# A change to a kernel

A Trainium2 kernel in Tile. Each change is traced through the code before it is run; then its result is given, and at the end why.

## The inputs

From the reference program:

~~~python
D_MODEL = 1024
BATCH = 1
SEQ = 512
DEPTH = 2
DEC_BATCH = 8
DEC_SEQ = 4
PAST_LEN = 1024
PAGE_SIZE = 128
N_MIXERS = 2
N_HGRN = (DEPTH + 1) // 2
N_DSA = DEPTH // 2
MEM_WIDTH = D_MODEL // 4
TOK_WIDTH = D_MODEL - MEM_WIDTH
MEM_HEADS = 4
MEM_HD = MEM_WIDTH // MEM_HEADS
N_MEM = 256
HGRN_DK = 128
HGRN_HEADS = TOK_WIDTH // HGRN_DK
HGRN_CHUNK = 32
HEAD_DIM = 128
N_Q_HEADS = TOK_WIDTH // HEAD_DIM
N_KV_HEADS = 2
IDX_HEADS = 8
IDX_DIM = 64
TOPK_MAX = 256
Q_BLOCK = 128
ROPE_THETA = 10000.0
D_FF = 2816
CONV_W = 3
EPS = 1e-6
HGRN_COLS = 4 * TOK_WIDTH + MEM_WIDTH
DSA_SIZES = (N_Q_HEADS * HEAD_DIM, N_KV_HEADS * HEAD_DIM, N_KV_HEADS * HEAD_DIM,
             IDX_HEADS * IDX_DIM, IDX_DIM, IDX_HEADS)
DSA_COLS = sum(DSA_SIZES) + MEM_WIDTH
kernel_name = 'hgrn2_dsa_memory_hybrid_step'
~~~

The reference program's inputs, by name, type and shape:

~~~text
x_prompt: float32 [1, 512, 1024]
x_sample: float32 [8, 4, 1024]
cache_k: float32 [1, 80, 128, 2, 128]
cache_v: float32 [1, 80, 128, 2, 128]
cache_idx_k: float32 [1, 80, 128, 64]
cache_mem_k: float32 [2, 8, 256, 4, 64]
cache_mem_v: float32 [2, 8, 256, 4, 64]
state_hgrn: float32 [1, 8, 6, 128, 128]
state_ffn_conv: float32 [2, 8, 2, 2816]
page_table: int32 [8, 8]
mem_prompt: float32 [1, 256, 1024]
norm_mix: float32 [2, 1024]
norm_ffn: float32 [2, 1024]
w_in_hgrn: float32 [1, 1024, 3328]
hgrn_lb_logits: float32 [2, 768]
hgrn_out_norm: float32 [1, 128]
w_in_dsa: float32 [1, 1024, 2120]
dsa_q_norm: float32 [1, 128]
dsa_k_norm: float32 [1, 128]
idx_k_norm: float32 [1, 64]
w_mem_kv: float32 [2, 1024, 512]
mem_q_norm: float32 [2, 64]
mem_k_norm: float32 [2, 64]
w_out: float32 [2, 1024, 1024]
w_ffn_gate: float32 [2, 1024, 2816]
w_ffn_up: float32 [2, 1024, 2816]
ffn_conv_w: float32 [2, 3, 2816]
ffn_conv_b: float32 [2, 2816]
w_ffn_down: float32 [2, 2816, 1024]
~~~

## The kernel

This version passes the check below. Parts that the changes do not touch are left out, as marked.

~~~python
import numpy as np
from contextlib import ExitStack
import concourse.bass as bass
import concourse.tile as tile
from concourse import mybir
F32 = mybir.dt.float32
F32R = mybir.dt.float32r
BF16 = mybir.dt.bfloat16
I32 = mybir.dt.int32
AF = mybir.ActivationFunctionType
ALU = mybir.AluOpType
AX = mybir.AxisListType
D = 1024
NS, NP = 32, 512
NT = NS + NP
HT = NT // 2
# ... lines 17 to 21 left out
TOK = 768
# ... lines 23 to 28 left out
class Pack:
    def __init__(self):
        self.parts, self.at, self.n = [], {}, 0
    def add(self, name, a):
        a = np.asarray(a)
        a = a.reshape(a.shape[0], -1)
        if a.shape[0] < 128:
            a = np.concatenate([a, np.zeros((128 - a.shape[0], a.shape[1]), a.dtype)])
        self.at[name] = (self.n, a.shape[1])
        self.parts.append(a)
        self.n += a.shape[1]
    def array(self):
        return np.ascontiguousarray(np.concatenate(self.parts, 1))
def feat(v):
    v = np.asarray(v)
    return np.moveaxis(v.reshape(v.shape[:-1] + (-1, 128)), -1, 0)
def unit_fm(w):
    return [w.reshape(8, 128, 128).transpose(1, 0, 2).reshape(128, 1024)]
def unit_tm(w, kt):
    n = w.shape[1]
    return [a.transpose(1, 0, 2).reshape(128, 1024) for a in w.reshape(8 // kt, kt, 128, n)]
def units_down(w, half):
    b = [w[(half * HF + f) * 128:(half * HF + f + 1) * 128, d * 128:(d + 1) * 128]
         for d in range(8) for f in range(HF)]
    return [np.stack(b[i:i + 8], 1).reshape(128, 1024) for i in range(0, len(b), 8)]
IQ_PERM = np.concatenate([np.concatenate([np.arange(32) + 64 * (2 * j + e) + 32 * half
                                          for half in range(2) for e in range(2)]) for j in range(4)])
def weight_units(i, order):
    cols = lambda w, a, n=128: w[:, a:a + n]
    wh, wd = i["w_in_hgrn"][0], i["w_in_dsa"][0]
    ik = np.concatenate([wd[:, 1792:1864], np.zeros((D, 56), wd.dtype)], 1)
    wiq = wd[:, 1280:1792][:, IQ_PERM]
    make = {
# ... lines 62 to 68 stand in the diff
        "ik": lambda: unit_fm(ik),
        "iq": lambda j: unit_fm(cols(wiq, 128 * j)),
        "dtm": lambda c: unit_tm(cols(wd, c, 256), 4),
        "dfm": lambda c: unit_fm(cols(wd, c)),
        "mq": lambda l: unit_tm(cols((wh, wd)[l], (4 * TOK, 1864)[l], 256), 4),
    }
    return np.stack([u for name, *args in order for u in make[name](*args)])
def params(i):
    p = Pack()
    p.add("g_mix", feat(i["norm_mix"]))
    p.add("g_mq", np.concatenate([np.asarray(i["mem_q_norm"])] * 2, 1).T)
    p.add("lbl", feat(i["hgrn_lb_logits"]))
    p.add("g_out", feat(i["hgrn_out_norm"]))
    p.add("g_ffn", feat(i["norm_ffn"]))
# ... lines 83 to 85 left out
    rep = lambda a: np.broadcast_to(np.asarray(a).reshape(1, -1), (128, np.asarray(a).size))
# ... lines 87 to 96 left out
def constants():
# ... lines 98 to 107 left out
    c.add("nbias", nb.reshape(32, 4, 8).transpose(1, 0, 2).reshape(128, 8))
# ... lines 109 to 127 left out
    c.add("steps", np.broadcast_to(steps.reshape(1, -1), (128, steps.size)).view(f))
# ... lines 129 to 131 left out
    m = np.ones((128, NT), f)
    m[:, 0:NS:TS] = 0
    m[:, NS::32] = 0
    tb.append(m)
    pos = positions()
    co, si = angles(64, pos)
    tb.append(np.concatenate([co, co], 1).T)
    tb.append(np.concatenate([si, -si], 1).T)
    co, si = angles(32, pos)
    tb.append(np.concatenate([co] * 4, 1).T)
    tb.append(np.concatenate([si, si, -si, -si], 1).T)
    tables = np.ascontiguousarray(np.stack(tb, 1))
    tp = np.zeros((128, 5), f)
    for j in range(4):
        tp[:, j] = 128 * j + np.arange(128)
    tp[:, 4] = PAST + np.arange(128) % 4
    co, si = angles(64, tp.reshape(-1))
    co, si = co.reshape(128, 5, 64), si.reshape(128, 5, 64)
    ci, sj = angles(32, tp.reshape(-1))
    ci, sj = ci.reshape(128, 5, 32), sj.reshape(128, 5, 32)
    ttab = np.zeros((128, 2, NT), f)
    q, i = np.concatenate([co, si], 2), np.concatenate([ci, sj], 2)
# ... lines 154 to 159 stand in the diff
    LAT = dict(pe=0.2, act=0.14, dve=0.13, pool=0.1)
    ROOM = dict(s=55, m=16, row=4, b=4)
    def __init__(self, plan=None):
        self.plan = plan
        self.uses, self.demand, self.pool, self.born, self.dies, self.held = {}, {}, {}, {}, {}, {}
        self.left, self.live = {}, dict.fromkeys(self.ROOM, 0)
        self.banks = [0.0] * self.ROOM["b"]
        self.t = dict(pe=0.0, dve=0.0, act=0.0, pool=0.0, sp=0.0, dma=0.0)
        self.ready, self.read, self.floor, self.rings = {}, {}, {}, {}
        self.gen = None
        self.table, self.psum, self.mine = None, set(), {}
        self.strict = 2
    def alloc(self, tag, name, tensor):
# ... lines 173 to 181 left out
        if self.plan is not None:
# ... lines 183 to 187 left out
    def use(self, names):
        for n in names:
            if n in self.pool:
# ... lines 191 to 193 left out
                if n in self.left:
                    self.left[n] -= 1
                    if self.left[n] == 0:
                        self.live[tag] -= 1
                        if tag == "b":
                            self.banks.append(self.read.get(tensor, 0.0))
    def holds(self):
        ev = {}
        for name, (key, step) in self.born.items():
            d = self.dies.get(name)
            ev.setdefault(key, []).append((step, d[1] if d and d[0] == key else None))
        out = {}
        for key, tiles in ev.items():
            last = max(max(a, b or 0) for a, b in tiles)
            live = [sum(a <= n and (b is None or b > n) for a, b in tiles) for n in range(last + 1)]
            peak = [sum(a <= n and (b is None or b >= n) for a, b in tiles) for n in range(last + 1)]
            out[key] = [(max(peak[n + 1:], default=live[n]) - live[n], live[n] - live[last], live[n]) for n in range(last + 1)]
        return out
    def takes(self, x, ahead):
        h = self.plan.held.get(x.key, [(0, 0, 0)])
        return h[min(x.steps + ahead, len(h) - 1)][0]
    def safe(self, gens, g=None):
        if not self.plan.held:
            self.plan.held = self.plan.holds()
        free = self.ROOM["s"] - self.live["s"] - (g is None)
        if g is not None:
# ... lines 220 to 222 left out
        for x in gens:
            n = x.steps + (x is g)
            h = self.plan.held.get(x.key)
            if h and n < len(h) and (n or g is not None and x.pri <= g.pri and self.strict > 1):
                todo.append((h[n][0] + sum(self.takes(y, y is g) for y in x.on), h[n][1]))
# ... lines 228 to 232 left out
    def room(self, g, gens):
        if self.plan is None:
            return 0.0
        d = self.plan.demand.get((g.key, g.steps + 1))
        if d is None:
            return 0.0
        if any(d[t] and self.live[t] + d[t] > self.ROOM[t] for t in d):
            return 1e9
        if self.strict > 0 and d["s"]:
            if self.live["s"] + d["s"] > self.ROOM["s"] - (g.margin if g.steps <= 1 and self.strict > 1 else 0) or not self.safe(gens, g):
# ... lines 243 to 245 left out
    def ring(self, tag, n, name):
# ... lines 247 to 249 left out
        r.append(name)
    def free(self, tag, n):
# ... lines 252 to 254 left out
        return max(self.read.get(r[-n], 0.0), self.ready.get(r[-n], 0.0))
    def go(self, eng, cost, ins, outs):
        s = self.t[eng]
        for n in ins:
            s = max(s, self.ready.get(n, 0.0))
        for n in outs:
            s = max(s, self.floor.get(n, 0.0))
        if eng == "dve":
            for n in outs:
# ... lines 264 to 268 left out
        for n in outs:
            self.ready[n] = e
            if eng == "dve":
                self.mine[n] = e
        if self.gen is not None:
            self.gen.t = max(self.gen.t, e)
class Engine:
    def __init__(self, eng, name, model, cost):
        self._e, self._n, self._m, self._c = eng, name, model, cost
    def __getattr__(self, name):
        f = getattr(self._e, name)
        def call(*args, **kw):
            aps = [(k, v) for k, v in [*enumerate(args), *kw.items()] if isinstance(v, bass.AP)]
            out_keys = ("out", "accum_out") if "out" in kw else (0, "accum_out")
            outs = [v.tensor.name for k, v in aps if k in out_keys]
            ins = [v.tensor.name for k, v in aps if k not in out_keys]
            self._c(self._n, self._m, name, args, kw, ins, outs)
            self._m.use(ins + outs)
# ... lines 287 to 293 left out
def cost(eng, model, name, args, kw, ins, outs):
    out = args[0] if args else kw["out"]
    n = size(out)
    if name in ("dma_start", "indirect_dma_start"):
        m = model
        at = m.t["pe"] if eng != "sp" or outs[0] not in m.floor else 0.0
        m.t[eng] = t = max(m.t[eng], at, m.floor.get(outs[0], 0.0)) + (1.1 if name[0] == "i" else 0.06)
        m.t["dma"] = max(m.t["dma"], t) + n * out.shape[0] * 4 / 200e3
        m.ready[outs[0]] = m.t["dma"] + 2.0
        if m.gen is not None:
# ... lines 304 to 308 left out
    psum = any(v.tensor.name in model.psum for v in aps)
# ... lines 310 to 327 left out
    elif eng == "act":
        c = 0.051 + n * 0.8333 / 1000 + (0 if psum else 0.043) + (0.093 * columns if n > 1 else 0)
        func = args[2]
        table = {AF.Exp: 1, AF.Ln: 1, AF.Silu: 2, AF.Tanh: 2}.get(func, model.table)
        if table != model.table:
            c += 1.3
            model.table = table
# ... lines 335 to 340 left out
    model.go(eng, c, ins, outs)
class Gen:
    def __init__(self, it, after, key, pri, margin):
        self.it, self.after, self.key, self.pri, self.margin = it, after, key, pri, margin
        self.t, self.need, self.done, self.steps, self.on = 0.0, [], False, 0, []
class Pump:
    def __init__(self, model):
        self.m, self.gens, self.dv, self.names = model, [], [], {}
    def make(self, it, after=None, pri=0, margin=0):
        name = (self.m.gen.key + "_" if self.m.gen else "") + it.__name__
        self.names[name] = n = self.names.get(name, 0) + 1
        return Gen(it, after, f"{name}{n}", pri, margin)
    def add(self, it, after=None, pri=5, margin=0):
        g = self.make(it, after, pri, margin)
        self.gens.append(g)
        self.gens.sort(key=lambda g: g.pri)
        return g
    def add_dve(self, it):
        g = self.make(it)
        self.dv.append(g)
        return g
    def ready(self, g):
        if g.after is not None and not g.after.done:
            return 1e9
        t = self.m.room(g, self.gens)
        if g.need is None:
            t = max(t, g.t)
        else:
            for n in g.need:
# ... lines 370 to 372 left out
                else:
                    t = max(t, self.m.ready.get(n.tensor.name, 1e9))
        return t
    def step(self, g, q):
# ... lines 377 to 380 left out
        except StopIteration:
            g.done = True
            q.remove(g)
        self.m.gen = None
    def ahead(self):
        while self.dv and self.m.t["dve"] <= self.m.t["pe"] + 1.0:
            self.step(self.dv[0], self.dv)
    def one(self):
        now = self.m.t["pe"] + 0.05
        for g in self.gens:
            if self.ready(g) <= now:
                self.step(g, self.gens)
                return True
        return False
    def next(self):
        return min([self.ready(g) for g in self.gens], default=1e9)
    def run(self, *need):
        while True:
            self.ahead()
            while self.one():
                self.ahead()
            t = max([self.m.floor.get(n.tensor.name, 0.0) if n.tensor.name[0] == "a" else
                     self.m.ready.get(n.tensor.name, 0.0) for n in need], default=0.0)
# ... lines 404 to 409 left out
    def idle(self):
        r = self.next()
        while r >= 1e9 and self.m.strict and not self.dv:
            self.m.strict -= 1
            r = self.next()
        found = r < 1e9 or bool(self.dv)
        if found:
            if self.dv and self.m.t["dve"] < r:
                self.step(self.dv[0], self.dv)
            else:
                self.m.t["pe"] = max(self.m.t["pe"], r)
                self.one()
        self.m.strict = 2
        return found
    def finish(self, g):
        while not g.done:
            self.ahead()
            if not self.one():
                assert self.idle(), self.state()
    def state(self):
        return "stuck", self.m.live, [(g.key, g.steps) for g in self.gens], sorted(
            n for n, k in self.m.left.items() if k and n[:2] != "m_")
    def space(self, tag):
        m = self.m
        while m.plan is not None and (m.live[tag] >= m.ROOM[tag] - (m.MAIN if tag == "s" else 0) or
                                      tag == "s" and not m.safe(self.gens)):
            self.ahead()
            if not self.one() and not self.idle():
                assert m.live[tag] < m.ROOM[tag], self.state()
                break
    def drain(self):
        while self.gens:
            self.finish(self.gens[0])
def program(ctx, tc, a, pat, cat_, order, plan):
    nc = tc.nc
    PSUM = bass.MemoryType.PSUM
    model = Model(plan)
    V, S, T = (Engine(e, n, model, cost) for e, n in ((nc.vector, "dve"), (nc.scalar, "act"), (nc.tensor, "pe")))
    G, Q = Engine(nc.gpsimd, "pool", model, cost), Engine(nc.sync, "sp", model, cost)
    cp = ctx.enter_context(tc.tile_pool(name="cp", bufs=1))
# ... lines 450 to 456 left out
    pump = Pump(model)
    uid = {}
    def nm(p):
        p = f"{p}_{model.gen.key}_" if model.gen else p + "_"
        uid[p] = n = uid.get(p, 0) + 1
        return f"{p}{n}"
    def take(tag, pool, shape, dt, name):
        if model.gen is None:
            pump.space(tag)
        name = nm(name)
        t = pool.tile(shape, dt, tag=tag, name=name)
        model.alloc(tag, name, t.tensor.name)
        return t
    def slot(dt=F32, name="s"):
        return take("s", sp, [128, NT], dt, name)
# ... lines 472 to 477 left out
    def acc(name="a"):
        t = pa.tile([128, 2, 512], F32, tag="a", name=nm(name))
        model.ring("a", 2, t.tensor.name)
        model.psum.add(t.tensor.name)
# ... lines 482 to 486 left out
    def pair():
        return slot(F32R, "hi"), slot(F32R, "lo")
    def halves(t):
        return t.rearrange("p (h n) -> p h n", h=2)
# ... lines 491 to 504 left out
    class Weights:
# ... lines 506 to 509 left out
        def ahead(self, loads):
            while self.loaded < min(loads, NUNITS):
                r = wp.tile([128, 1024], F32, tag="raw", bufs=3, name=nm("raw"))
                model.floor[r.tensor.name] = 0.0
                model.ring("raw", 3, r.tensor.name)
                Q.dma_start(r, a["w"][self.loaded])
                self.raw[self.loaded] = r
                self.loaded += 1
        def _cut(self):
            u = self.cut
            self.ahead(u + 1)
            raw = self.raw.pop(u)
            hi = wp.tile([128, 1024], F32R, tag="hi", name=nm("whi"))
            lo = wp.tile([128, 1024], F32R, tag="lo", name=nm("wlo"))
            model.ring("hi", 3, hi.tensor.name)
            model.ring("lo", 3, lo.tensor.name)
# ... lines 526 to 531 left out
            self.ahead(self.cut + 3)
        def next(self):
            u = self.used
            self.used += 1
            while self.cut < min(u + (3 if u else 1), NUNITS):
# ... lines 537 to 539 left out
    def want(*name):
        order.append(name)
    def mm3(out, wh, wl, xh, xl, first, last):
        for n, (w, x) in enumerate(((wh, xh), (wh, xl), (wl, xh))):
            T.matmul(out, x, w, start=first and n == 0, stop=last and n == 2, skip_group_check=True)
    def proj_fm(blocks, xs, ks=None):
        ac = acc()
        ks = ks if ks is not None else range(len(xs))
        for n, k in enumerate(ks):
            xh, xl = xs[k]
            wh, wl = blocks(k)
            pump.run(ac, xh, xl, wh, wl)
            first, last = n == 0, n == len(xs) - 1
            for i, (w, x) in enumerate(((wh, xh), (wh, xl), (wl, xh))):
                for h in range(2):
                    T.matmul(ac[:, h, :HT], w, x[:, h * HT:(h + 1) * HT],
                             start=first and i == 0, stop=last and i == 2, skip_group_check=True)
        return ac[:, :, :HT]
    def fm(*name, xs, ks=None):
# ... lines 559 to 565 stand in the diff
            hi, lo = W.next()
# ... lines 567 to 573 stand in the diff
                    for i, (w, x) in enumerate(((hi, xh), (hi, xl), (lo, xh))):
                        for h in range(2):
                            T.matmul(ac[:, h, :HT], w[:, sl], x[:, h * HT:(h + 1) * HT],
                                     start=u == 0 and k == 0 and i == 0, stop=u == 1 and k == 3 and i == 2,
                                     skip_group_check=True)
        return [ac[:, :, :HT] for ac in acs]
    def proj_tm(*name, xs):
        want(*name)
        a0, a1 = acc(), acc()
        outs = [a0[:, 0, 0:256], a0[:, 0, 256:512], a0[:, 1, 0:256], a0[:, 1, 256:512], a1[:, 0, 0:256]]
        for u in range(2):
            hi, lo = W.next()
            for j in range(5):
                for k in range(4):
                    xh, xl = xs[4 * u + k]
                    sl = slice(k * 256, (k + 1) * 256)
                    if k % 2 == 0:
                        pump.run(outs[j], xh, xl, hi, lo)
                    mm3(outs[j], hi[:, sl], lo[:, sl], tok(xh, j), tok(xl, j),
                        u == 0 and k == 0 and j % 2 == 0, u == 1 and k == 3)
        return outs
    def scale_rows(p, r):
        if model.t["act"] < model.t["dve"]:
# ... lines 597 to 599 left out
    def split(src, parts=None, sl=slice(0, NT)):
        hi, lo = parts or pair()
        S.activation(hi[:, sl], src, AF.Copy)
        V.tensor_sub(lo[:, sl], src, hi[:, sl].bitcast(F32))
        return hi, lo
    def split2(src, parts, sl):
        hi, lo = parts
        S.activation(hi[:, sl], src, AF.Copy)
        yield [hi]
        V.tensor_sub(lo[:, sl], src, hi[:, sl].bitcast(F32))
    def rsqrt(v, out=None, p=128):
        n = v.shape[1]
        i, t = small(n, I32)[:p], small(n)[:p]
        y = out if out is not None else small(n)[:p]
        V.tensor_scalar(i, v.bitcast(I32), 1, None, op0=ALU.logical_shift_right)
        V.tensor_scalar(y.bitcast(I32), i, -1.0, MAGIC, op0=ALU.mult, op1=ALU.add)
        V.tensor_scalar(v, v, -0.5, None, op0=ALU.mult)
        for _ in range(3):
# ... lines 618 to 625 left out
    X = [cp.tile([128, NT], F32, name=f"x{d}") for d in range(8)]
    class Norm:
        def __init__(self, gain):
            self.gain, self.h, self.a = gain, [], slot(name="sqa")
        def add(self, d):
            g = self.gain[:, d:d + 1]
            hi, lo = pair()
            q = self.a if d == 0 else slot(name="sq")
            if d == 7:
                S.activation(q, X[d], AF.Square)
            S.activation(hi, X[d], AF.Copy, scale=g)
            V.scalar_tensor_tensor(lo, X[d], g, hi.bitcast(F32), op0=ALU.mult, op1=ALU.subtract)
            self.h.append((hi, lo))
            if d < 7:
                S.activation(q, X[d], AF.Square)
            if d:
                (V if d == 7 else G).tensor_add(self.a, self.a, q)
        def finish(self):
            self.rs = cp.tile([128, 5], F32, name=nm("rs"))
            self.rb = slot(name="rb")
            return pump.add(self._finish())
        def _finish(self):
# ... lines 648 to 651 left out
            rs = rms(st[:, 0:5], D, self.rs)
            yield [rs]
            b0, b1 = bank("rb"), bank("rb")
# ... lines 655 to 657 left out
            S.activation(self.rb[:, NS:], b0, AF.Copy)
            S.activation(self.rb[:, 0:NS], b1[:, :NS], AF.Copy)
    def scaled(ac, rb):
        t = slot(name="sc")
        V.tensor_mul(halves(t), ac, halves(rb))
        return t
    def mem_load(raw):
        t = slot(name="mem")
        S.dma_start(v3(t[:, :512], 2, 256), a["memT"][:, 2 * len(raw):2 * len(raw) + 2, :])
        raw.append(t)
    def mem_kv(l, raw):
        while len(raw) < 2:
            mem_load(raw)
        want("mkv", l)
        ac = acc("mkv")
        for u in range(4):
            if len(raw) < min(u + 3, 4):
                mem_load(raw)
            pump.run(raw[u])
            xh, xl = split(raw[u][:, :512], sl=slice(0, 512))
            hi, lo = W.next()
            for m in range(2):
                for k in range(2):
                    sl = slice(512 * k, 512 * k + 512)
                    ms = slice(256 * k + 128 * m, 256 * k + 128 * m + 128)
                    pump.run(ac, xh, xl, hi, lo)
                    mm3(ac[:, m, :], hi[:, sl], lo[:, sl], xh[:, ms], xl[:, ms], u == 0 and k == 0, u == 3 and k == 1)
# ... lines 685 to 689 left out
        def rest():
            yield [sq]
            ss = small(8)
            V.tensor_reduce(ss, v3(sq[:, :512], 8, 64), axis=AX.X, op=ALU.add)
# ... lines 694 to 706 left out
        return kt, mv, pump.add(rest())
    def mem_q(l, j, ac):
        q, sq = slot(name="mq"), slot(name="mqs")
        S.activation(halves(q), ac, AF.Copy, scale=pc("g_mq")[:, l:l + 1])
        S.activation(halves(sq), ac, AF.Square)
# ... lines 712 to 718 left out
    def row_scale(v, nh, n, rs, out):
        rb = rs.unsqueeze(2).to_broadcast([128, 5, nh])
        V.tensor_mul(v3(v, 5, nh), v3(v, 5, nh), rb)
        V.tensor_mul(v3(v, 5, nh), v3(v, 5, nh), rb)
        V.tensor_scalar(v, v, 1.0 / n, EPS, op0=ALU.mult, op1=ALU.add)
        rsqrt(v, out)
        V.tensor_mul(v3(out, 5, nh), v3(out, 5, nh), rb)
    def mem_samples(l, qs, norm, info):
# ... lines 727 to 731 left out
        yield [ss, norm.rs]
        row_scale(ss, 4, 64, norm.rs, rq)
        V.tensor_scalar(rs, rq, 0.125, None, op0=ALU.mult)
        info["rs"] = rs
# ... lines 736 to 742 left out
        for j in range(2):
# ... lines 744 to 746 left out
            for e in range(2):
                pr = slice(64 * e, 64 * e + 64)
                V.tensor_mul(zv[pr, :, 2 * j + e, :], v3(qs[j][0][pr, 0:NS], NB, TS),
                             v3(bb[pr, 32 * j:32 * j + 32], NB, TS))
            qz.append(z)
        kvs = [sample_kv(l, b) for b in range(4)]
        o = slot(name="mo")
        for g in range(2):
# ... lines 755 to 763 left out
            V.tensor_reduce(mx, sb[:, :256], axis=AX.X, op=ALU.max)
# ... lines 765 to 785 left out
        info["o"] = o
    def mem_prompts(l, qs, kt, mv, cat, info, after, pri):
        def prompt(j, tp):
            yield [lambda: "rs" in info]
            rs = info["rs"]
            pts = []
            for e in range(2):
                h, pr = 2 * j + e, slice(64 * e, 64 * e + 64)
# ... lines 794 to 799 left out
                V.tensor_reduce(mx, v3(sb, 2, 256), axis=AX.X, op=ALU.max)
# ... lines 801 to 819 left out
                pts.append(pt)
            yield pts
            ob = bank("mo")
            for e in range(2):
                h, pr = 2 * j + e, slice(64 * e, 64 * e + 64)
# ... lines 825 to 827 left out
            if cat[6 + j] is None:
                cat[6 + j] = pair()
            yield from split2(ob[:, 0:256], cat[6 + j], slice(NS + 256 * tp, NS + 256 * tp + 256))
        def join():
            yield [lambda: "o" in info and cat[6] and cat[7]]
            o = info["o"]
# ... lines 834 to 836 left out
                for j in range(2):
                    T.transpose(ot[:, 256 * j + 128 * g:256 * j + 128 * g + 128], o[:, 256 * g + 128 * j:256 * g + 128 * j + 128], ident)
            for j in range(2):
                hi, lo = cat[6 + j]
                for e in range(2):
                    pr = slice(64 * e, 64 * e + 64)
                    src = ot[pr, 256 * j:256 * j + 256].rearrange("p (g b h t) -> p g b h t", g=2, b=4, h=8)[:, :, :, 2 * j + e, :]
                    d = lambda t: t[pr, 0:NS].rearrange("p (g b t) -> p g b t", g=2, b=4)
                    S.activation(d(hi), src, AF.Copy)
                    yield [hi]
                    V.tensor_sub(d(lo), src, d(hi).bitcast(F32))
        return [pump.add(prompt(j, tp), after=after, pri=pri) for j in range(2) for tp in range(2)] + [pump.add(join(), pri=pri)]
    def sample_kv(l, b):
        k, v = slot(name="ck"), slot(name="cv")
# ... lines 851 to 861 stand in the diff
        S.dma_start(cst[:, :NF * 16], a["cst"][l])
        SE = 514
        h = norm_in.h
        fin = norm_in.finish()
        rb = norm_in.rb
        for half in range(2):
            h2 = []
            for i in range(HF):
                f = half * HF + i
                ac = fm("gate", l, f, xs=h)
                up = None
                if not fin.done:
                    up = fm("up", l, f, xs=h)
                    pump.finish(fin)
# ... lines 876 to 879 left out
                V.tensor_mul(ext[:, 2:242], ac[:, 0, NS:HT], rb[:, NS:HT])
                V.tensor_mul(ext[:, 242:514], ac[:, 1, :], rb[:, HT:])
                V.tensor_mul(es[:, :, 2:6], v3(ac[:, 0, 0:NS], NB, TS), v3(rb[:, 0:NS], NB, TS))
# ... lines 883 to 889 left out
                S.activation(c, c, AF.Silu)
                u = scaled(up if up is not None else fm("up", l, f, xs=h), rb)
                V.tensor_mul(u[:, NS:], u[:, NS:], c[:, 0:512])
                V.tensor_mul(v3(u[:, 0:NS], NB, TS), v3(u[:, 0:NS], NB, TS), csamp(c))
                h2.append(split(u))
            want("down", l, half)
            cur = [None, 8]
            def blocks(_):
# ... lines 898 to 902 left out
            for d in range(8):
                ac = proj_fm(blocks, h2)
                V.tensor_add(halves(X[d]), ac, halves(X[d]))
                if half == 1:
                    if each is not None:
                        each(d)
                    if norm is not None:
                        norm.add(d)
                    else:
                        Q.dma_start(a["yT"][:, d, :], X[d])
# ... lines 913 to 915 left out
    def lower_bound():
        l0, l1 = v3(pc("lbl"), 2, 6)[:, 0, :], v3(pc("lbl"), 2, 6)[:, 1, :]
        m, e0, e1 = (small(6) for _ in range(3))
# ... lines 919 to 930 left out
    def hgrn_head(hd, q, f, lb, m, vt, ons):
# ... lines 932 to 935 left out
        S.activation(f, f, AF.Tanh, scale=0.5)
        S.activation(q, q, AF.Silu)
# ... lines 938 to 943 left out
        V.tensor_tensor_scan(b, m, f, 0.0, op0=ALU.mult, op1=ALU.add)
# ... lines 945 to 950 left out
        S.activation(kd, b, AF.Exp, scale=-1.0)
# ... lines 952 to 959 left out
        yield [lambda: len(vts) > hd // 2]
        ss = small(5)
        o = slot(name="o")
        state = [None]
        st = {}
        def front(blk):
            cols = slice(NS + 128 * blk, NS + 128 * blk + 128)
            sb = bank("sc")
            T.matmul(sb[:, 0:128], kd[:, cols], q[:, cols], start=True, stop=True, skip_group_check=True)
            T.transpose(sb[:, 128:256], k[:, cols], ident)
# ... lines 970 to 979 left out
        def middle(blk):
# ... lines 981 to 987 left out
            for c in range(4):
                n = 4 * blk + c
                s1 = ns[:, 128 * c:128 * c + 128]
                states.append(state[0])
                if state[0] is None:
                    V.tensor_copy(s1, ub[:, 0:128])
                else:
                    V.scalar_tensor_tensor(s1, state[0], e[:, NS + 32 * n + 31:NS + 32 * n + 32],
                                           ub[:, 128 * c:128 * c + 128], op0=ALU.mult, op1=ALU.add)
                state[0] = s1
            st[blk] = sc, ns, states
        def back(blk):
# ... lines 1000 to 1002 left out
            for c in range(4):
                if states[c] is not None:
# ... lines 1005 to 1010 left out
        def samples():
# ... lines 1012 to 1015 left out
            for g in range(2):
# ... lines 1017 to 1020 left out
                s0s.append(s0)
# ... lines 1022 to 1028 left out
            for g in range(2):
                yield [kt, vm, s0s[g]]
                ub = bank("u")
                pr = slice(32 * g, 32 * g + 32)
# ... lines 1033 to 1035 left out
                for b4 in range(4):
                    bi = 4 * g + b4
                    sl = slice(128 * b4, 128 * b4 + 128)
# ... lines 1039 to 1050 left out
        sg = pump.add(samples(), pri=1)
        if model.gen:
            model.gen.on.append(sg)
# ... lines 1054 to 1064 left out
        G.dma_start(a["st_p"][hd], state[0])
        yield [lambda: sg.done, ss]
# ... lines 1067 to 1070 left out
        on = ons[hd] = slot(name="on")
# ... lines 1072 to 1077 left out
    def key_rope(k, gain, tabs, rs, nh, d, t1):
# ... lines 1079 to 1087 left out
        for i in range(n):
            c4 = tabs[i][:, 0:hf].unsqueeze(1).to_broadcast([128, nh, hf])
            s4 = tabs[i][:, hf:].unsqueeze(1).to_broadcast([128, nh, hf])
            for sl, other in ((slice(0, hf), slice(hf, d)), (slice(hf, d), slice(0, hf))):
# ... lines 1092 to 1098 left out
    def rope_fm(ac, cos, sin, gain=None):
        out, t2 = slot(name="rq"), slot(name="t2")
        c, s = halves(cos), halves(sin)
        lo, hi = slice(0, 64), slice(64, 128)
        if gain is None:
            V.tensor_mul(halves(out), ac, c)
            V.tensor_mul(halves(t2)[lo], ac[hi], s[hi])
            V.tensor_mul(halves(t2)[hi], ac[lo], s[lo])
        else:
            k = dict(op0=ALU.mult, op1=ALU.mult)
            V.scalar_tensor_tensor(halves(out), ac, gain, c, **k)
            V.scalar_tensor_tensor(halves(t2)[lo], ac[hi], gain[hi], s[hi], **k)
            V.scalar_tensor_tensor(halves(t2)[hi], ac[lo], gain[lo], s[lo], **k)
# ... lines 1112 to 1119 left out
    W.ahead(1)
    for d in range(8):
        if d == 4:
            W.ahead(2)
        Q.dma_start(X[d], a["xT"][:, d, :])
    Q.dma_start(C[:, :e2], a["consts"][:, :e2])
    W.ahead(4)
    Q.dma_start(P[:, e1:], a["params"][:, e1:])
    Q.dma_start(C[:, e2:], a["consts"][:, e2:])
    norm = Norm(gmix[:, 0, :])
    h = norm.h
    mq = fm2("mq", 0, xs=h, before=norm.add)
    fin = norm.finish()
    mq = [mem_q(0, j, ac) for j, ac in enumerate(mq)]
    lb = lower_bound()
    pads = []
    for e in range(2):
# ... lines 1137 to 1141 left out
        pads.append((scs, scS, qd,
                     bass.AP(tensor=qd.tensor, offset=qd.offset, ap=[qd.ap[0], [36, NB], [1, TS]])))
    m = table(0)
    rb = norm.rb
    cat = [None] * 8
    def token_major(outs):
        row = []
        if not fin.done:
            pump.finish(fin)
        for j, ac in enumerate(outs):
            if j % 2 == 0:
                row.append(slot(name="v"))
            S.activation(row[-1][:, 256 * (j % 2):256 * (j % 2) + 256], ac, AF.Copy, scale=norm.rs[:, j:j + 1])
# ... lines 1155 to 1169 stand in the diff
            pump.finish(fin)
            f, q = scaled(f, rb), scaled(q, rb)
        else:
            f = scaled(f, rb)
            q = scaled(fm("hfm", 128 * hd, xs=h), rb)
# ... lines 1175 to 1192 stand in the diff
    ptb = cp.tile([128, 64], I32, name="ptb")
    pt_ap = a["pt"]
    S.dma_start(ptb, bass.AP(tensor=pt_ap.tensor, offset=pt_ap.offset, ap=[[0, 128], [1, 64]]))
    iidx = cp.tile([128, 32], I32, name="iidx")
    p4 = v3(ptb, 32, 2)
    for e in range(2):
        pr = slice(64 * e, 64 * e + 64)
        V.tensor_scalar(iidx[pr], p4[pr, :, e], 64.0, cc("iota64")[pr], op0=ALU.mult, op1=ALU.add)
    ptv = cp.tile([128, 8], I32, name="ptv")
    for s in range(8):
        S.dma_start(ptv[16 * s:16 * s + 16, :], bass.AP(tensor=pt_ap.tensor, offset=pt_ap.offset + s, ap=[[0, 16], [8, 8]]))
    vidx = cp.tile([128, 4, 8], I32, name="vidx")
    V.tensor_scalar(vidx[:, 0, :], ptv, 64.0, cc("iota16"), op0=ALU.mult, op1=ALU.add)
    for i in range(1, 4):
        V.tensor_scalar(vidx[:, i, :], vidx[:, 0, :], float(i), None, op0=ALU.add)
# ... lines 1208 to 1215 left out
    def index_gathers(b):
# ... lines 1217 to 1219 left out
        ckT.append(t)
    ffn(0, norm, n1, index_gathers)
    norm = n1
    h = norm.h
    fin = norm.finish()
    tt = [slot(name="tt") for _ in range(2)]
    for i, t in enumerate(tt):
# ... lines 1227 to 1230 left out
    cat = [None] * 8
    info, done, memraw = {}, {}, []
    finished = lambda *names: all(n in done and done[n].done for n in names)
# ... lines 1234 to 1240 left out
    def index_keys():
# ... lines 1242 to 1252 left out
        V.tensor_reduce(ss, v3(sq[:, :320], 5, 64), axis=AX.X, op=ALU.add)
        rs = rms(ss, 64)
        yield [rs]
        yield from key_rope(ikv, pc("g_ik"), itab, rs, 1, 64, ikr)
# ... lines 1257 to 1272 left out
    def index_prompt():
# ... lines 1274 to 1276 left out
        for i in range(len(jobs) + 2):
# ... lines 1278 to 1284 left out
            if i >= 2:
# ... lines 1286 to 1295 left out
                if hh == 7:
                    V.tensor_add(sc[:, n - 128:n], sc[:, n - 128:n], cc("cbias"))
                    pump.add_dve(choose_prompt(tq))
# ... lines 1299 to 1306 left out
    def choose_prompt(tq):
        n = 128 * (tq + 1)
        sc = isc[tq]
        yield from choose(sc[:, :n], 128)
# ... lines 1311 to 1315 left out
    def index_sample():
        yield [iqs, ikn, *ckT, lambda: finished("index_keys")]
        rows = []
        for g in range(2):
# ... lines 1320 to 1322 left out
            pr = lambda b4: slice(32 * b4, 32 * b4 + 32)
            q = lambda b4: iqs[:, 32 * (4 * g + b4):32 * (4 * g + b4) + 32]
            for e in range(2):
                b = bank("de")
                hf = slice(64 * e, 64 * e + 64)
# ... lines 1328 to 1335 left out
            rows.append(R)
            yield []
        yield [*rows]
        b = bank("is")
# ... lines 1340 to 1347 left out
        sgen.append(pump.add(choose_sample(sc, junk, y, 256), pri=0))
    def choose_sample(sc, junk, y, k):
        ints, f = small(8, I32), small(12)
        rej, base, cand = ints[:, 0:1], ints[:, 1:2], ints[:, 2:5]
        sg, init, dig, thr = (f[:, i:i + 1] for i in range(4))
# ... lines 1353 to 1360 left out
        V.tensor_scalar(sg, neg[:, 0:1], -2.0, 1.0, op0=ALU.mult, op1=ALU.add)
        V.tensor_scalar(init, neg[:, 0:1], -(NEWK + 1 - 2 * k) / 4, -k / 4, op0=ALU.mult, op1=ALU.add)
        V.tensor_scalar(y, sc, sg, None, op0=ALU.mult)
# ... lines 1364 to 1380 left out
        V.tensor_mul(thr, base.bitcast(F32), sg)
# ... lines 1382 to 1394 left out
        for i, sl in enumerate((slice(0, 256), slice(256, SEG))):
            V.tensor_tensor_scan(junk[:, sl], ones.to_broadcast([128, sl.stop - sl.start]), y[:, sl], off[:, i:i + 1],
                                 op0=ALU.mult, op1=ALU.add)
        V.scalar_tensor_tensor(junk, junk, 0.0, y, op0=ALU.is_gt, op1=ALU.mult)
        V.scalar_tensor_tensor(junk, sc, thr, junk, op0=ALU.is_lt, op1=ALU.add)
        for s in range(4):
            p = slice(32 * s, 32 * s + 32)
            V.tensor_scalar(sbias[:, 256 * s:256 * s + 256], junk[p, 0:256], NEG, None, op0=ALU.mult)
            V.tensor_scalar(sbias[:, 1024 + 8 * s:1032 + 8 * s], junk[p, 256:], NEG, None, op0=ALU.mult)
    def keys():
        yield kraw
        ss = small(10)
        for i, t in enumerate(kraw):
# ... lines 1408 to 1411 left out
            V.tensor_reduce(ss[:, 4 * i:4 * i + 2 * n], v3(sq[:, :256 * n], 2 * n, 128), axis=AX.X, op=ALU.add)
# ... lines 1413 to 1415 left out
        for i, t in enumerate(kraw):
            n = 2 if i < 2 else 1
            yield from key_rope(v3(t[:, :256 * n], n, 256), pc("g_k"), qtab[2 * i:2 * i + n], rs[:, 4 * i:4 * i + 2 * n], 2, 128, kr[i])
# ... lines 1419 to 1435 left out
    def query_scale():
        yield [lambda: finished(*range(6))]
        yield [qss]
        row_scale(qss, 6, 128, norm.rs, rq)
# ... lines 1440 to 1443 left out
        for hd in range(6):
            T.transpose(b[:, 32 * hd:32 * hd + 32], rq[0:NS, 24 + hd:25 + hd].to_broadcast([NS, 128]), ident[0:NS, 0:NS])
        for hd in range(6):
# ... lines 1447 to 1449 left out
    def sample_scores():
        def load(n):
            ts = []
            for b4 in range(4):
# ... lines 1454 to 1456 left out
                ts.append(t)
            return ts
        ks = load(0)
        for n in range(8):
            yield []
            nx = load(n + 1) if n < 7 else None
            yield [*ks, lambda: finished("query_scale"), qS]
            sb = bank("ss")[:, 0:256]
            for kv in range(2):
                for b4 in range(4):
                    T.matmul(sb[32 * b4:32 * b4 + 32], qv[:, 4 * (n // 4) + b4, kv, :],
                             v3(ks[b4][:, :512], 2, 2, 128)[:, :, kv, :], start=kv == 0, stop=kv == 1,
                             skip_group_check=True)
            S.activation(srows[n // 4][:, 256 * (n % 4):256 * (n % 4) + 256], sb, AF.Copy)
            ks = nx
# ... lines 1472 to 1479 left out
    def prompt_attn(hd):
        g = hd // 3
        yield [rqs, *kT, lambda: finished("keys"), lambda: finished("query_scale")]
        for tq in range(4):
# ... lines 1484 to 1509 left out
            S.activation(outs[hd][:, NS + 128 * tq:NS + 128 * tq + 128], ob[:, 0:128], AF.Copy)
    def sample_attn(g, ready):
        p = srows[g]
        mx, su, nb, ri = small(3), small(1), small(1), small(1)
        yield [lambda: sgen and sgen[0].done, sbias, p, lambda: finished("scores")]
        for i in range(3):
            sl = slice(512 * i, min(512 * i + 512, NEWK))
# ... lines 1517 to 1521 left out
        V.tensor_reduce(nb, mx, axis=AX.X, op=ALU.max)
        V.tensor_scalar(nb, nb, -(128 ** -0.5), None, op0=ALU.mult)
        yield [nb]
        S.activation(p, p, AF.Exp, bias=nb, scale=128 ** -0.5, accum_out=su)
# ... lines 1526 to 1530 left out
        for j in range(2):
# ... lines 1532 to 1537 left out
            pts.append(t)
# ... lines 1539 to 1544 left out
        ready.extend([pts, pn])
    def sample_values(g, ready):
        yield [lambda: finished("scores") and len(vtok) == 3]
        def load(n):
            ts = []
            for b4 in range(4):
                t = slot(name="cv")
                gather(t[:, :512], a["cv"], vidx[:, n, 4 * g + b4:4 * g + b4 + 1])
                ts.append(t)
# ... lines 1554 to 1556 left out
        for n in range(4):
            yield []
            nx = load(n + 1) if n < 3 else None
            yield [lambda: bool(ready), *vs]
            pts, pn = ready
# ... lines 1562 to 1582 left out
        for hd in range(6):
            kv, r = hd // 3, hd % 3
            src = ot[:, 128 * kv:128 * kv + 128].rearrange("p (b r) -> p b r", b=4)[:, :, 12 * kv + 4 * r:12 * kv + 4 * r + 4]
            S.activation(v3(outs[hd][:, 16 * g:16 * g + 16], 4, 4), src, AF.Copy)
    def joined(hd):
        yield [lambda: finished(f"prompt{hd}", "values0", "values1"), outs[hd]]
        cat[hd] = pair()
        yield from split2(outs[hd], cat[hd], slice(0, NT))
    for part in ORDER:
        if part == "index":
            cosI, sinI = table(3), table(4)
            ac = fm("ik", xs=h)
            iq0 = fm("iq", 0, xs=h)
            pump.finish(fin)
            ikw = scaled(ac, norm.rb)
            V.tensor_mul(cosI, cosI, norm.rb)
            V.tensor_mul(sinI, sinI, norm.rb)
# ... lines 1600 to 1603 left out
            done["index_keys"] = pump.add(index_keys(), pri=0)
            iq = [rope_fm(iq0, cosI, sinI)] + [rope_fm(fm("iq", j, xs=h), cosI, sinI) for j in range(1, 4)]
# ... lines 1606 to 1617 left out
            pump.add(index_prompt(), after=done["index_keys"], pri=1)
            pump.add(index_sample(), pri=1)
        elif part == "k":
            kraw.extend(token_major(proj_tm("dtm", 768, xs=h)))
            kr = [slot(name="kr") for _ in range(3)]
            kT = [slot(name="kT") for _ in range(2)]
            done["keys"] = pump.add(keys(), pri=2)
        elif part == "q":
            hd = len(qT)
            if hd == 0:
                cosF, sinF = table(1), table(2)
            ac = fm("dfm", 128 * hd, xs=h)
            s = slot(name="qsq")
            S.activation(halves(s), ac, AF.Square)
            qT.append(rope_fm(ac, cosF, sinF, pc("g_q")))
            done[hd] = pump.add(query_squares(hd, s), pri=2)
            if hd == 5:
                qS = slot(name="qS")
                qv = v3(qS[:, :512], NB, 2, 32)
                done["query_scale"] = pump.add(query_scale(), pri=2)
                eb = cp.tile([NS, 256], BF16, name="eb")
                ex = slot(name="ex")
                S.dma_start(ex[0:NS, :256], a["expand"])
                V.tensor_copy(eb, ex[0:NS, :256])
                srows = [row(name="sr") for _ in range(2)]
                done["scores"] = pump.add(sample_scores(), pri=3)
        elif part == "attn":
            outs = [slot(name="ct") for _ in range(6)]
            for hd in range(6):
                done[f"prompt{hd}"] = pump.add(prompt_attn(hd), pri=4)
            for g in range(2):
                r = []
                x = pump.add(sample_attn(g, r), pri=3)
                done[f"values{g}"] = pump.add(sample_values(g, r), pri=3)
                done[f"values{g}"].on.append(x)
            for hd in range(6):
                pump.add(joined(hd), pri=4)
        elif part == "v":
            vtok.extend(token_major(proj_tm("dtm", 1024, xs=h)))
            for i in range(2):
                Q.dma_start(a["v_p"][256 * i:256 * i + 256].rearrange("(j p) c -> p j c", p=128), v3(vtok[i][:, :512], 2, 256))
            Q.dma_start(a["v_s"], vtok[2][0:NS, :256])
        elif part == "mq":
            mq = [mem_q(1, j, ac) for j, ac in enumerate(fm2("mq", 1, xs=h))]
            pump.add(mem_samples(1, mq, norm, info), pri=3)
        elif part == "mkv":
            kt1, mv1, r1 = mem_kv(1, memraw)
            mem_prompts(1, mq, kt1, mv1, cat, info, r1, 5)
        elif part == "mem":
            mem_load(memraw)
    pump.drain()
    W.sub = V
    norm = Norm(gffn[:, 1, :])
    out_proj(1, cat, norm)
    ffn(1, norm, None)
    assert W.used == NUNITS
    return model
class Traced(Exception):
    pass
OUTS = dict(yT=(128, 8, NT), st_p=(6, 128, 128), st_s=(6, 128, NB, 128), k_p=(512, 256), v_p=(512, 256),
            ik_p=(512, 64), k_s=(32, 256), v_s=(32, 256), ik_s=(32, 64), mem_k=(2, 256, 256), mem_v=(2, 256, 256),
            conv=(128, 2, NF, 18))
def kernel(**inputs):
    import concourse.bacc as _bacc
    from concourse.bass_utils import run_bass_kernel_spmd as _run
    i = {n: np.asarray(v) for n, v in inputs.items()}
    p = params(i)
    c, tables, ttab, expand = constants()
    cont = np.ascontiguousarray
    x = np.concatenate([i["x_sample"].reshape(NS, D), i["x_prompt"].reshape(NP, D)])
    npool = i["cache_k"].shape[1]
    arrays = dict(
        xT=cont(x.T.reshape(8, 128, NT).transpose(1, 0, 2)),
        memT=cont(i["mem_prompt"][0].T.reshape(8, 128, 256).transpose(1, 0, 2)),
        params=p.array(), consts=c.array(), tables=tables, ttab=ttab, expand=expand,
        hst=cont(i["state_hgrn"][0].transpose(1, 2, 0, 3)),
        cmkT=cont(i["cache_mem_k"].reshape(2, NB, 256, 2, 128).transpose(0, 1, 4, 3, 2).reshape(2, NB, 128, 512)),
        cmv=cont(i["cache_mem_v"].reshape(2, NB, 256, 256)),
        cikT=cont(i["cache_idx_k"][0].transpose(0, 2, 1).reshape(npool * 64, 128)),
        ckT=cont(i["cache_k"][0].transpose(0, 3, 2, 1).reshape(npool * 128, 256)),
        cv=cont(i["cache_v"][0].reshape(npool * 64, 512)),
        pt=cont(i["page_table"].reshape(1, 64)),
        cst=cont(i["state_ffn_conv"].reshape(DEPTH, NB, 2, NF, 128).transpose(0, 4, 3, 1, 2).reshape(DEPTH, 128, NF * 16)),
    )
    plan = None
    for real in (False, True):
        nc = _bacc.Bacc("TRN2", target_bir_lowering=False, num_devices=1)
        aps = {n: nc.dram_tensor(n, v.shape, mybir.dt.from_np(v.dtype), kind="ExternalInput").ap()
               for n, v in arrays.items()}
        aps["w"] = nc.dram_tensor("w", (NUNITS, 128, 1024), F32, kind="ExternalInput").ap()
        aps.update({n: nc.dram_tensor(n, s, F32, kind="ExternalOutput").ap() for n, s in OUTS.items()})
# ... lines 1709 to 1719 left out
    y = g["yT"].transpose(1, 0, 2).reshape(D, NT).T
    cv = g["conv"].transpose(1, 3, 2, 0).reshape(2, 18, FF)
    cvs = cv[:, 2:].reshape(2, NB, 2, FF)
    return (cont(y[NS:].reshape(1, NP, D)), cont(y[:NS].reshape(NB, TS, D)),
            g["st_p"].reshape(1, 1, 6, 128, 128), cont(g["st_s"].transpose(2, 0, 1, 3).reshape(1, NB, 6, 128, 128)),
            g["k_p"].reshape(1, 1, NP, 2, 128), g["v_p"].reshape(1, 1, NP, 2, 128), g["ik_p"].reshape(1, 1, NP, 64),
            g["k_s"].reshape(1, NB, TS, 2, 128), g["v_s"].reshape(1, NB, TS, 2, 128), g["ik_s"].reshape(1, NB, TS, 64),
            g["mem_k"].reshape(2, 1, 256, 4, 64), g["mem_v"].reshape(2, 1, 256, 4, 64),
            cont(cv[:, None, 0:2]), cont(cvs))
~~~

## The check

Each version is built for the chip and then run in the instruction-level simulator with its race detector on. The run must end, and the outputs must be finite and agree with the reference within bounds. A version can fail by a data race, a semaphore race, a deadlock, NaN or inf, wrong values, a read of memory that it has not written, or a refusal by the build. The simulator fills memory that was never written with NaN and refuses most reads of bytes that still belong to an earlier tile. Tile gives a tile its slot at its first write; tiles of one tag take their slots in the order in which the code first writes them, while other ready work may be reordered; a deadlock over slots is found when the kernel is built.

## Change 1, to the kernel above

~~~diff
--- before.py
+++ after.py
@@ -62,7 +62,7 @@
         "mkv": lambda l: unit_tm(i["w_mem_kv"][l], 2),
         "hfm": lambda c: unit_fm(cols(wh, c)),
         "hi": lambda j: unit_tm(cols(wh, 2 * TOK + 256 * j, 256), 4),
-        "out": lambda l, d: unit_fm(cols(i["w_out"][l], 128 * d)),
+        "out": lambda l, d: unit_tm(cols(i["w_out"][l], 128 * d, 256).reshape(8, 128, 256)[LAST].reshape(D, 256), 4),
         "gate": lambda l, f: unit_fm(cols(i["w_ffn_gate"][l], 128 * f)),
         "up": lambda l, f: unit_fm(cols(i["w_ffn_up"][l], 128 * f)),
         "down": lambda l, half: units_down(i["w_ffn_down"][l], half),
@@ -154,6 +154,8 @@
     ttab[:, 0, :512] = q[:, :4].reshape(128, 512)
     ttab[:, 1, :448] = np.concatenate([q[:, 4], i.reshape(128, 320)], 1)
     return c, tables, ttab, expand
+LAST = [6, 7, 0, 1, 2, 3, 4, 5]
+MIX = "0 1 hi 2 hi 3 4 hi 5 mem g g g g g g".split()
 ORDER = "index q q q q q q k v attn mq mkv".split()
 NUNITS = 199
 class Model:
@@ -559,7 +561,7 @@
         want(*name)
         hi, lo = W.next()
         return proj_fm(lambda k: (hi[:, k * 128:(k + 1) * 128], lo[:, k * 128:(k + 1) * 128]), xs, ks)
-    def fm2(*name, xs, before=None):
+    def fm2(*name, xs, before=None, ks=range(8)):
         want(*name)
         acs = acc(), acc()
         for u in range(2):
@@ -567,7 +569,7 @@
             for k in range(4):
                 if before:
                     before(4 * u + k)
-                xh, xl = xs[4 * u + k]
+                xh, xl = xs[ks[4 * u + k]]
                 for c, ac in enumerate(acs):
                     sl = slice(256 * k + 128 * c, 256 * k + 128 * c + 128)
                     pump.run(ac, xh, xl, hi, lo)
@@ -851,11 +853,17 @@
         Q.dma_start(k[:, :512], a["cmkT"][l, b])
         Q.dma_start(v3(v[:, :512], 2, 256), a["cmv"][l, b].rearrange("(m p) c -> p m c", p=128))
         return k, v
+    def cat_ready(cat, k):
+        while cat[k] is None or any(x.tensor.name not in model.ready for x in cat[k]):
+            pump.ahead()
+            if not pump.one():
+                assert pump.idle(), pump.state()
     def out_proj(l, cat, norm):
-        for d in range(8):
-            ac = fm("out", l, d, xs=cat, ks=[6, 7, 0, 1, 2, 3, 4, 5])
-            V.tensor_add(halves(X[d]), ac, halves(X[d]))
-            norm.add(d)
+        for d in range(0, 8, 2):
+            acs = fm2("out", l, d, xs=cat, before=lambda n: cat_ready(cat, LAST[n]), ks=LAST)
+            for c, ac in enumerate(acs):
+                V.tensor_add(halves(X[d + c]), ac, halves(X[d + c]))
+                norm.add(d + c)
     def ffn(l, norm_in, norm, each=None):
         cs = v3(slot(name="cs")[:, :NF * 18], NF, 18)
         cst = slot(name="cst")
@@ -1155,15 +1163,29 @@
         return row
     info = {}
     pump.add(mem_samples(0, mq, norm, info), pri=0)
-    vts, ons, gens = [], {}, []
-    for hd in (0, 1, "hi", 2, "hi", 3, 4, "hi", 5, "mem"):
-        if hd == "hi":
+    def gate(hd, sg):
+        yield [sg]
+        S.activation(sg, sg, AF.Silu)
+        yield [sg, lambda: gens[hd].done]
+        yield [ons[hd]]
+        V.tensor_mul(sg, sg, ons[hd])
+        cat[hd] = pair()
+        yield [sg]
+        yield from split2(sg, cat[hd], slice(0, NT))
+    vts, ons, gens, gates = [], {}, [], []
+    for part in MIX:
+        if part == "hi":
             vts.append(token_major(proj_tm("hi", len(vts), xs=h)))
             continue
-        if hd == "mem":
+        if part == "mem":
             kt0, mv0, r0 = mem_kv(0, [])
-            mg = mem_prompts(0, mq, kt0, mv0, cat, info, r0, 6)
+            mem_prompts(0, mq, kt0, mv0, cat, info, r0, 6)
             continue
+        if part == "g":
+            hd = len(gates)
+            gates.append(pump.add(gate(hd, scaled(fm("hfm", 3 * TOK + 128 * hd, xs=h), rb)), pri=3))
+            continue
+        hd = int(part)
         f = fm("hfm", TOK + 128 * hd, xs=h)
         if hd == 0:
             q = fm("hfm", 128 * hd, xs=h)
@@ -1175,18 +1197,6 @@
         if hd >= 3:
             pump.finish(gens[hd - 3])
         gens.append(pump.add(hgrn_head(hd, q, f, lb, m, lambda n: vts[n], ons), after=gens[hd - 2] if hd >= 2 else None, pri=2, margin=8))
-    def gate(hd, sg):
-        yield [sg]
-        S.activation(sg, sg, AF.Silu)
-        yield [sg, lambda: gens[hd].done]
-        yield [ons[hd]]
-        V.tensor_mul(sg, sg, ons[hd])
-        cat[hd] = pair()
-        yield [sg]
-        yield from split2(sg, cat[hd], slice(0, NT))
-    gg = [pump.add(gate(hd, scaled(fm("hfm", 3 * TOK + 128 * hd, xs=h), rb)), pri=3) for hd in range(6)]
-    for g in (*mg, *gg):
-        pump.finish(g)
     norm = Norm(gffn[:, 0, :])
     out_proj(0, cat, norm)
     n1 = Norm(gmix[:, 1, :])
~~~

### Trace

1. The hunks in order.
- `"out"`: the weight units change from `unit_fm` of 128 columns to `unit_tm(..., 4)` of 256 columns, with row blocks permuted by `LAST`. Shapes and host layout only.
- `LAST` and `MIX` are added as module constants.
- `fm2` gains `ks=range(8)` and reads `xs[ks[4 * u + k]]`.
- `cat_ready` is added. `out_proj` makes four `fm2` calls, each taking two tiles of PSUM tag "a", then adds into `X[d + c]` and calls `norm.add(d + c)`.
- `gate` moves above the loop, the loop runs over `MIX`, `mg` is dropped, and the six gates become parts "g". Tag "s".
- The `gg` list and `for g in (*mg, *gg): pump.finish(g)` are removed.

2. Does the host layout match the device slices? `cols(w_out[l], 128 * d, 256)` is [1024, 256]. After `reshape(8, 128, 256)[LAST]`, new block n is old block `LAST[n]`. `unit_tm(w, 4)` reshapes to (2, 4, 128, 256) and gives two units of [128, 1024]. In unit u, columns 256k..256k+255 hold block `LAST[4u + k]`. The device takes `sl = slice(256 * k + 128 * c, ...)` against `xs[ks[4 * u + k]]` with `ks=LAST`.
- d=0, u=0, k=0: weight rows 768..895 meet `cat[6]`; c=0 gives output columns 0..127, c=1 gives 128..255.
- d=2, u=0, k=2: rows 0..127 meet `cat[0]`, columns 256..511, added to `X[2]` and `X[3]`.
- d=6, u=1, k=3: `LAST[7] = 5`, rows 640..767 meet `cat[5]`, columns 768..1023, added to `X[6]` and `X[7]`.
Rows and columns agree. `LAST` is defined below `weight_units` but is read at call time.

3. Does the unit count still equal `NUNITS = 199`? The old code took 8 calls of 1 unit per layer, the new code 4 calls of 2 units, so 8 both times. `want("out", l, d)` is recorded once per call and `make` returns two units, matching the two `W.next()` calls. The gate units follow "mem" as before.

4. Are the accumulation flags right? `start=u == 0 and k == 0 and i == 0` is set for each h and each c. A tile of `[128, 2, 512]` fp32 puts h=0 and h=1 in separate 2 KiB banks, so two tiles give four banks with one group each. The Trainium skill, page "PSUM — Partial Sum Buffer", says a first matmul clears the written-bits only of the bank that holds its output, so no group clears another. HT is 272 columns, under the 512 limit. The adds `V.tensor_add(halves(X[d + c]), ac, halves(X[d + c]))` have one PSUM input each, which is legal on VectorE.

5. Can the "a" ring lock? The pool line is left out; `model.ring("a", 2, ...)` indicates two slots. At d=0 both are first written at u=0, k=0, and their earlier owners are gates 4 and 5, whose `scaled` reads are traced before. At d=2 the slots are released by the two adds of d=0, which depend on matmuls traced earlier. Generators use `bank(...)`, tag "b", in the printed lines. No cycle forms.

6. The removed `pump.finish` loop guaranteed that every `cat[k]` was written before `out_proj`. What replaces it? `before(4 * u + k)` runs ahead of the read of `xs`, and `cat_ready` loops while `cat[k] is None` or a name is missing from `model.ready`. That entry is set in `go` by `self.ready[n] = e` at the first traced write to the tensor, whatever columns it covers.
For k = 0..5, `gate` ends in `split2(sg, cat[hd], slice(0, NT))`. There `hi` is written whole, then `lo` whole. Both names are present only after the `tensor_sub`, so these six pairs are complete when read.

7. Is the same true of `cat[6]` and `cat[7]`, read first? Each has three writers.
- `prompt(j, 0)` writes columns 32..287.
- `prompt(j, 1)` writes columns 288..543.
- `join` writes columns 0..31, after `"o" in info and cat[6] and cat[7]`.
The first prompt to end creates the pair and writes one range of `hi` and `lo`. At that point `cat_ready(cat, 6)` returns. The matmuls read `x[:, 0:272]` and `x[:, 272:544]`, all 544 columns. The test therefore covers one writer of three. The question is whether the other two are traced by then anyway.

8. Layer 1 closes at once: `pump.drain()` stands before `out_proj(1, cat, norm)`, so all writers are done.

9. Layer 0, by hand. The prompts and `join` are added at "mem" with pri 6, the lowest priority. Heads have pri 2, gates pri 3. Between "mem" and `out_proj(0)` lie six `fm` calls, 8 k-steps of 6 matmuls each, 288 matmuls of 272 columns, with a `pump.run` before each k-step. In `run`, `while self.one()` steps every generator that is ready at the modelled PE time, low priority included. `one` passes over a generator that is not ready, so the prompts advance in the gaps of the heads.
Against that, heads 3, 4 and 5 may still be running (head 5 waits on head 3 through `after`), and they load VectorE and ScalarE, which pushes back the ready times of the prompt chains. The prompts start only after `r0` and `"rs" in info`, and each holds a softmax chain of several yields for two heads. They also compete for four "b" banks and for "s" slots through `room`.

10. The two cases. If all five generators end during the gate projections, `cat_ready(cat, 6)` returns at once and the data is whole. If they do not, the loop stops at the first finished `prompt(0, tp)`. One `pump.run(ac, xh, xl, hi, lo)` follows, which steps only what is ready and waits only on names already in `ready`. `join` needs `cat[7]` to exist, then transposes and four activation and subtract pairs, each with a yield. It cannot be expected to end inside that one call. The matmuls are then traced before the missing writes, Tile orders them as reads before those writes, and TensorE reads columns of the `cat[6]` tiles that this tile has not written. The slots come from the recycled tag "s", so the simulator refuses the read. The cost lines and most of the prompt bodies are left out, so the modelled times cannot be formed.

11. Remaining places. `gate` refers to `gens` and `ons`, bound before its first step. `Norm(gffn[:, 0, :])` takes `sqa` while generators are live; `norm.add(0)` writes it first. The `h` pairs, 16 slots, have their last read in the sixth gate projection, so `ROOM["s"] = 55` is relieved before `norm.add` takes new pairs. `norm.add` runs d = 0..7 in order. Generator steps inside `cat_ready` between `W.next()` and the matmuls take no weight units in the printed lines.

12. Weighing. Layout, counts, flags and the PSUM ring close. The one open place is the read of `cat[6]` and `cat[7]` in `out_proj(0)`, where no printed line requires the second prompt or `join` to have ended. The outcome rests on the modelled schedule. The lowest priority, the late start after `r0` and the contention from three heads make it somewhat more likely that a writer is still pending, `join` above all. The forecast is a refused read of bytes not yet written under the new tile, with a pass as the close second.

Verdict before the run: it reads memory that it has not written, or goes out of bounds (chance of passing: 42 in 100).

### Result

The version read memory that it had not written, or went out of bounds.

~~~text
RuntimeError: Attempt to read data for sbuf tensor hi_prompt1_1_3509 (id: 457) accessed memory that's potentially conflicting with
  - on_hgrn_head2_1_1520 (line 469, 
~~~

## Trying a fix

Steps 7 and 10 found it: `hi_prompt1_1` is the `hi` of `cat[6]`, made by the first prompt. Its unwritten columns still belong to `on_hgrn_head2_1`; the message is cut after that. The repair must require all four prompts and `join`; the gates' whole-tile test suffices.

~~~diff
--- before.py
+++ after.py
@@ -1180,5 +1180,5 @@
         if part == "mem":
             kt0, mv0, r0 = mem_kv(0, [])
-            mem_prompts(0, mq, kt0, mv0, cat, info, r0, 6)
+            mg = mem_prompts(0, mq, kt0, mv0, cat, info, r0, 6)
             continue
         if part == "g":
@@ -1198,4 +1198,6 @@
             pump.finish(gens[hd - 3])
         gens.append(pump.add(hgrn_head(hd, q, f, lb, m, lambda n: vts[n], ons), after=gens[hd - 2] if hd >= 2 else None, pri=2, margin=8))
+    for g in mg:
+        pump.finish(g)
     norm = Norm(gffn[:, 0, :])
     out_proj(0, cat, norm)
~~~

`mg` again holds the four prompts and `join`, and `finish` traces every write to `cat[6]` and `cat[7]` before `out_proj(0)` reads them. The gates stay free to end inside `cat_ready`. No new tile or unit is added. What remains is that `sqa`, two "a" tiles and cut weights may be taken while gates are live, so a stuck plan or a slot deadlock is possible, but unlikely, since `h` is released by then. Chance of passing: 83 in 100.

The patched version passed the check.

The message names a tile of `cat[6]`, and the pass bears out that a pending writer of it was the fault; it does not show which one was late, nor whether a writer of `cat[7]` was pending too, and the patched version was not run on a chip. The patch cures it. It adds a little order: `mg[2]` and `mg[3]` end before `Norm` and the first `fm2`, though `cat[7]` is needed only one k-step later. The gates keep the change's waiting. Layer 1 needs no mending, since `pump.drain()` precedes its `out_proj`.

## Why change 1 failed

The check's rule decides: the simulator refuses most reads of bytes that still belong to an earlier tile, and it refused this one. Before the change, `for g in (*mg, *gg): pump.finish(g)` had every writer traced before `out_proj`, so that Tile made the matmuls wait for the writes. By the code a chip would be harmed too (not run): the matmul would take stale values, which are then added into `X`.

The trace in hindsight. Step 7 decided it, and step 10 followed it to the refused read.

One phrase of step 10 is false: "waits only on names already in `ready`". In `run`, a name beginning with "a", such as the accumulator `ac`, is taken from `self.m.floor`. The finding is unaffected.

The result settles the doubt of steps 9, 10 and 12: a writer of `cat[6]` was still pending in layer 0. It does not say which one, so "`join` above all" remains a guess. Step 5 rested on the left-out pool line, and steps 9 and 10 on left-out cost lines, prompt bodies and the end of `run`. The pass of the patched version bears out steps 2 to 5: the layout, the counts, the flags and the "a" ring hid no second fault that the check finds.

To carry over. When a change replaces "finish these generators" by a readiness test keyed on the tensor name, list every writer of each tile with its column range. A test that turns true at the first traced write is sufficient where that write covers all that the reader takes and no later write changes it, or where something else has the remaining writers traced before the read.
